# A change to a kernel

A Trainium2 kernel in raw Bass. Each change is traced through the code before it is run; then its result is given, and at the end why.

## The inputs

From the reference program:

~~~python
D_MODEL = 2048
BATCH = 1
SEQ = 256
DEPTH = 1
GRID_W = 64
D_ATTN = D_MODEL // 2
HEAD_DIM = 128
N_ATTN_HEADS = D_ATTN // HEAD_DIM
WIN_R = 8
WIN_C = 16
D_REC = D_MODEL - D_ATTN
REC_BLOCKS = 8
REC_BLOCK_W = D_REC // REC_BLOCKS
CONV_W = 4
C_RG = 8.0
D_IN_PROJ = 3 * D_ATTN + 2 * D_REC
D_FF = -(-8 * D_MODEL // (3 * 256)) * 256
D_PLE = 256
EPS = 1e-6
NEG_INF = -1e9
GLA_HEADS = 4
GLA_DK = 64
GLA_DV = 128
GLA_GATE_RANK = 16
GLA_TAU = 16.0
GLA_CHUNK = 64
DIL_HEADS = 12
DIL_PATTERNS = ((128, 1), (512, 4), (2048, 16))
ROPE_THETA = 500000.0
ROPE_DIM = HEAD_DIM // 4
MASK_VALUE = -1e30
PEER_HEADS = 8
PEER_NKEYS = 128
PEER_NEXPERTS = PEER_NKEYS * PEER_NKEYS
PEER_QDIM = 256
PEER_TOPK = 16
PEER_TOKEN_BLOCK = 128
GLA_QK_W = GLA_HEADS * GLA_DK
GLA_V_W = GLA_HEADS * GLA_DV
DIL_W = DIL_HEADS * HEAD_DIM
MIX_W = GLA_V_W + DIL_W
IN_SPLITS = (GLA_QK_W, GLA_QK_W, GLA_V_W, GLA_GATE_RANK, GLA_GATE_RANK, GLA_V_W, DIL_W, DIL_W, DIL_W)
IN_W = sum(IN_SPLITS)
def setup_inputs(seed=0):
    out = dict(first_inputs(seed))
    for name, value in second_inputs(seed + 1).items():
        if name != "x":
            out[name + "_2"] = value
    return out
def setup_inputs(seed=0):
    import zlib
    import numpy as np
    out = dict(_drawn_inputs(seed))
    spreads = {}
    factors = {'rpb': 4.123,
     'b_rg_a': 8.0,
     'b_rg_i': 8.0,
     'g_attn_out': 3.862,
     'g_rec_out': 3.746,
     'g_mix_post': 2.938,
     'g_ffn_pre': 3.043,
     'g_ffn_post': 3.99,
     'g_ple_pre': 7.586,
     'g_ple_post': 4.067,
     'norm1_g_2': 5.567,
     'gla_up_f_2': 3.262,
     'gla_bias_f_2': 6.991,
     'gla_up_b_2': 3.577,
     'gla_bias_b_2': 7.076,
     'gla_out_g_2': 25.692,
     'q_norm_g_2': 8.0,
     'k_norm_g_2': 8.0,
     'norm2_g_2': 33.68}
    for name, (base, spread) in spreads.items():
        noise = np.random.default_rng([zlib.crc32(name.encode()), seed]).standard_normal(out[name].shape)
        drawn = base * np.exp(spread * noise) if base else spread * noise
        out[name] = jnp.asarray(drawn.astype(out[name].dtype))
    for name, factor in factors.items():
        out[name] = (out[name] * factor).astype(out[name].dtype)
    return out
~~~

## The kernel

This version passes the check below. Parts that the changes do not touch are left out, as marked.

~~~python
import numpy as np
import concourse.bass as bass
from concourse import mybir
from contextlib import ExitStack
F32 = mybir.dt.float32
F32R = mybir.dt.float32r
U32 = mybir.dt.uint32
BF16 = mybir.dt.bfloat16
ALU = mybir.AluOpType
ACT = mybir.ActivationFunctionType
AX = mybir.AxisListType
P = 128
T = 256
TT = T // P
D = 2048
KB = D // P
# ... lines 17 to 19 left out
NCH = 512
# ... lines 21 to 26 left out
NKEY = 128
NT = 192
QT = T - NT
PIECE = 1024
STAGES = [("in1", 80), ("out1", 32), ("ffn", 176), ("down", 88), ("gate", 36), ("in2", 96),
          ("out2", 32), ("query", 32), ("peer_down", 256), ("peer_up", 256)]
ROUND0, _n = {}, 0
for _name, _pieces in STAGES:
    ROUND0[_name] = _n // 4
    _n += _pieces
PIECES = _n
ROUNDS = PIECES // 4
def after(name, pieces):
    return 4 * ROUND0[name] + pieces
# ... lines 41 to 53 left out
def shape_constants():
    c = np.zeros((P, NCONS), np.float32)
    lane = np.arange(P)
    def put(name, a):
        o, w = CONS[name]
        c[:, o:o + w] = np.asarray(a, np.float32).reshape(P, w)
# ... lines 60 to 62 left out
    half = 16
    inv = np.float32(500000.0) ** (-np.arange(half, dtype=np.float32) / np.float32(half))
    ang = (np.arange(T, dtype=np.float32)[:, None] * inv[None, :]).astype(np.float32)
    put("cos", np.cos(ang).reshape(TT, P, half).transpose(1, 0, 2))
    put("sin", np.sin(ang).reshape(TT, P, half).transpose(1, 0, 2))
    put("scan", np.broadcast_to(np.arange(T) % 64 != 0, (P, T)))
# ... lines 69 to 71 left out
    col = np.arange(64)
    start = np.clip(col - 8, 0, 48)
    near = (col[None] >= start[:, None]) & (col[None] < start[:, None] + 16)
    band = np.where(near, 0.0, -1e9)[lane % 64].astype(np.float32)
    q = np.arange(T)
    gap = np.abs(q[:, None] - q[None, :])
    times = (gap <= 64).astype(np.float32) + (gap % 4 == 0) + (gap % 16 == 0)
# ... lines 79 to 85 stand in the diff
        def sem(name):
            return ctx.enter_context(nc.semaphore(name))
        base = -(-nc.sbuf_base // 32) * 32
        ctx.enter_context(nc.sbuf_tensor("whole", [P, (nc.sbuf_top - nc.sbuf_base - 32) // 4], F32))
        def place(name, shape, at, dt=F32):
            return nc.alloc_sbuf_tensor_at(name, shape, dt, offset=base + at)
        cons_sb = place("cons_sb", [P, NCONS], 0)
        cols_sb = place("cols_sb", [P, NCOLS], NCONS * 4)
        X_AT = 8032
        STATS = 320
        small = place("small", [P, STATS], X_AT - 4 * STATS)
        rbc = place("rbc", [P, T], 4608)
        dg = place("dg", [P, TT, P], 5632)
        assert (NCONS + NCOLS) * 4 <= 4608 and 5632 + 1024 <= X_AT - 4 * STATS
        i_t, j_t = (place(n, [P, T], 1024 * k) for k, n in enumerate(("i_t", "j_t")))
# ... lines 101 to 105 left out
        assert 4096 + 1536 * HOTS + 512 <= X_AT
        RING_AT = X_AT + 32768
        W_AT = RING_AT + 40960
        assert base + W_AT + 131072 <= nc.sbuf_usable_end, (base, nc.sbuf_usable_end)
        xx = place("xx", [P, KB, 2, T], X_AT, F32R)
        xh, xl = xx[:, :, 0, :], xx[:, :, 1, :]
        raw = place("raw", [P, 4, PIECE], RING_AT)
        hi = place("hi", [P, 4, PIECE], RING_AT + 16384, F32R)
        lo = place("lo", [P, 2, PIECE], RING_AT + 32768, F32R)
        hx = place("hx", [P, TT, D], W_AT)
        xn = place("xn", [P, TT, D], W_AT + 16384)
# ... lines 117 to 127 left out
        ps = ctx.enter_context(nc.psum_tensor("ps", [P, 8, 512], F32))
        loaded = [sem(f"loaded{k}") for k in range(4)]
        hi_done, unit_used, half_used = sem("hi_done"), sem("unit_used"), sem("half_used")
        lo_done = [sem(f"lo_done{k}") for k in range(4)]
        free_d, free_a = sem("free_d"), sem("free_a")
        x_hi, x_lo = sem("x_hi"), sem("x_lo")
        dch, ach = sem("dve_chain"), sem("act_chain")
# ... lines 135 to 170 left out
        out_stored = sem("out_stored")
# ... lines 172 to 181 left out
        hot_i_done = sem("hot_i_done")
        act_gated = sem("act_gated")
        gate_split = sem("gate_split")
        gated_done, hh_done, hl_done = sem("gated_done"), sem("hh_done"), sem("hl_done")
        fin_done = sem("fin_done")
# ... lines 187 to 193 stand in the diff
        def xr(n):
            return ps[:, 4 + n % 4, 0:XRW]
        t_z0 = place("t_z0", [P, 8, T], Z_AT)
        xc = place("xc", [P, 8, T], Z_AT + 8320)
# ... lines 198 to 216 left out
        sq_sum, sq_one = (place(n, [P, T], A1 + 14336 + 1024 * k)
                          for k, n in enumerate(("sq_sum", "sq_one")))
        y = place("y", [P, TT, D], W_AT + 16384)
        gbc = place("gbc", [P, D], W_AT + 32768)
# ... lines 221 to 249 left out
        GZ = Z_AT + 36864
# ... lines 251 to 262 left out
        wgd = place("wgd", [P, KB, 32], GZ + 28672)
        wgd_h = place("wgd_h", [P, KB, 32], GZ + 28672 + 2048, F32R)
        wgd_l = place("wgd_l", [P, KB, 32], GZ + 28672 + 4096, F32R)
        gd_t = place("gd_t", [32, T], GZ + 28672 + 6400)
        up = place("up", [32, 512], GZ + 28672 + 7424)
# ... lines 268 to 279 left out
        qry_t = place("qry_t", [P, KB, T], W2_AT)
        keys_t = place("keys_t", [P, KB, NKEY], W2_AT + 16384)
        sc_rest = place("sc_rest", [P, 32, NKEY], W2_AT + 24576)
# ... lines 283 to 287 left out
        top_u = place("top_u", [P, 32, 16], R_AT + 2048, U32)
        best = place("best", [P, 16, 16], R_AT + 6144)
        pos = place("pos", [P, 16, 16], R_AT + 7168, U32)
        pos_a = place("pos_a", [P, 16, 16], R_AT + 8192, U32)
        pos_b = place("pos_b", [P, 16, 16], R_AT + 9216, U32)
        route = place("route", [P, 3, 256], R_AT + 12288)
        top_ps = ps[:, 4, :].rearrange("p (n k) -> p n k", k=16)
        top_i = ps[:, 5, :].rearrange("p (n k) -> p n k", k=16)
        pos_f = ps[:, 6, :].rearrange("p (c n) -> p c n", c=2)
        RSUM = 296
# ... lines 298 to 310 stand in the diff
        key_f = place("key_f", [P, 2, QT], TAB_AT + 1536)
        lane = place("lane", [P, 1], TAB_AT + 2048)
        lo_x = place("lo_x", [P, 2, PIECE], X_AT, F32R)
        def lo_up(k):
# ... lines 315 to 328 stand in the diff
        def tokens_of(m):
            return slice(HOTS * m, HOTS * m + HOTS)
        def gated_before(j):
            return 0 if j < GATE0 else HOTS * min(2 * (j - GATE0) + 1, GROUPS)
        hx_end = place("hx_end", [P, TT, D], X_AT + 8192)
        class Chain:
# ... lines 335 to 346 left out
            def link(self, ins):
                self.inc(ins)
                self.wait()
            def enter(self, reg, per):
                self.reg, self.per, self.k = reg, per, 0
            def leave(self, times):
                assert self.k == self.per, (self.k, self.per)
# ... lines 354 to 373 left out
        def _(sp):
            x_in = x.rearrange("(a p) n -> p a n", a=TT)
            def x_part(c):
                f = slice(c * NCH, (c + 1) * NCH)
                sp.dma_start(hx[:, :, f], x_in[:, :, f]).then_inc(got_x[c], 16)
            def first_piece(c):
                sp.dma_start(raw[:, c, :], stream[c]).then_inc(loaded[c], 16)
            sp.dma_start(hx[:, :, 0:T], x_in[:, :, 0:T]).then_inc(got_first_x, 16)
            sp.dma_start(raw[:, 0, 0:NCH], stream[0][:, 0:NCH]).then_inc(got_first, 16)
            sp.dma_start(raw[:, 0, NCH:], stream[0][:, NCH:]).then_inc(loaded[0], 16)
            sp.dma_start(hx[:, :, T:NCH], x_in[:, :, T:NCH]).then_inc(got_x[0], 16)
            first_piece(1)
            x_part(1)
            first_piece(2)
# ... lines 388 to 398 stand in the diff
                    sp.wait_ge(fin_done, n + half[0] + 1)
                    f = slice(c * NCH + half[0] * T, c * NCH + half[1] * T)
                    sp.dma_start(out[tt * P:(tt + 1) * P, f], hx_end[:, tt, f])\
                        .then_inc(out_stored, 16)
            sp.wait_ge(out_stored, 16 * 9)
        @block.gpsimd
        def _(pool):
            def take_lo(i, k, first):
                first_of_all = first and k == 0
                pool.wait_ge(*((first_hi, 1) if first_of_all else (hi_done, i * 4 + (k + 1))))
                for half, used in enumerate((half_used, unit_used)):
                    if first_of_all and half:
                        pool.wait_ge(hi_done, 1)
                    if not (first and k < 2):
                        pool.wait_ge(used, i * 4 + (k - 1))
                    n = slice(half * NCH, (half + 1) * NCH)
                    nc.gpsimd.tensor_tensor(lo[:, k % 2, n], raw[:, k, n],
                                            hi[:, k, n].bitcast(F32), ALU.subtract)\
                        .then_inc(lo_done[k], 1)
            for k in range(4):
                take_lo(0, k, True)
            with pool.Fori(1, UP0) as i:
                for k in range(4):
                    take_lo(i, k, False)
            def up_lo(r):
                pool.wait_ge(hi_done, (UP0 + r) * 4 + 1)
                for half, used in enumerate((half_used, unit_used)):
                    pool.wait_ge(used, (UP0 + r) * 4 - (3 if r else 1))
                    n = slice(half * NCH, (half + 1) * NCH)
                    nc.gpsimd.tensor_tensor(lo_up(0)[:, n], raw[:, 0, n],
                                            hi[:, 0, n].bitcast(F32), ALU.subtract)\
                        .then_inc(lo_done[0], 1)
            def fetch_act(q):
                nc.gpsimd.indirect_dma_start(
# ... lines 433 to 457 stand in the diff
            act.dma_start(cons_sb[:, 0:P], cons[:, 0:P]).then_inc(got_ident, 16)
            act.dma_start(cols_sb[:], cols).then_inc(got_cols, 16)
            act.wait_ge(idle_set, 1)
            nc.scalar.activation(st(WARM), idle[:, 0:1], ACT.Sqrt)
            ahead = set()
            def take_hi(i, k, first=False):
                if isinstance(i, int) and (i, k) in ahead:
                    return
                act.wait_ge(loaded[k], i * 16 + 16)
                if not first:
                    act.wait_ge(unit_used, i * 4 + (k - 3))
                nc.scalar.activation(hi[:, k, :], raw[:, k, :], ACT.Copy).then_inc(hi_done, 1)
# ... lines 470 to 478 left out
            def x_squares(n, c):
# ... lines 480 to 485 left out
                for tt in range(TT):
                    if (n, c, tt) == (4, 3, 1):
                        act.wait_ge(h_new, 16)
                    f = slice(c * NCH, (c + 1) * NCH)
# ... lines 490 to 501 left out
            def norm(n, gain, following):
# ... lines 503 to 507 left out
                else:
# ... lines 509 to 513 left out
                    act.wait_ge(loaded[0], 16)
                    nc.scalar.activation(hi[:, 0, NCH:], raw[:, 0, NCH:], ACT.Copy)\
                        .then_inc(hi_done, 1)
                    act.dma_start(cons_sb[:, P:], cons[:, P:]).then_inc(got_const, 16)
# ... lines 518 to 541 left out
            act.dma_start(wg[:], w_gates).then_inc(got_wg, 16)
            act.dma_start(band_sb[:], band).then_inc(got_wg, 16)
# ... lines 544 to 575 left out
            def bias_load():
                act.wait_ge(gates_done, 4)
                act.dma_start(bias[:], rpb).then_inc(got_bias, 16)
# ... lines 579 to 658 left out
            def first_gain(c):
                f = slice(c * NCH, (c + 1) * NCH)
                act.dma_start(gbc[:, f], gains[0, :, f]).then_inc(got_first_gain[c], 16)
            first_gain(0)
            def post_squares(name):
                ends = OUT1_ENDS if name == "out1" else [22 * (c + 1) for c in range(4)]
                a0 = {"out1": 8, "down": 56}[name]
                def squares(where):
# ... lines 667 to 669 left out
                    for tt in range(TT):
                        if where == 3 and tt == 0:
                            act.wait_ge(last_tt, 1 + (name == "down"))
                        elif where == 3 or tt == 0:
                            act.wait_ge(unit_used, after(name, ends[where]))
# ... lines 675 to 721 left out
            act.dma_start(gbc[:], gains[1]).then_inc(got_gain, 16)
# ... lines 723 to 725 left out
            for c in range(4):
# ... lines 727 to 730 left out
                if c == 3:
                    act.wait_ge(unit_used, after("down", 66 + 3))
                    act.dma_start(p_sb[:], p_t).then_inc(got_ple, 16)
# ... lines 734 to 744 left out
            def sigmoids(c):
                if c < 3:
                    act.wait_ge(unit_used, after("gate", 9 * c + 9))
# ... lines 748 to 751 left out
                for tt in range(TT):
                    if c == 3:
                        act.wait_ge(*((unit_used, after("gate", 35)) if tt else (last_tt, 3)))
# ... lines 755 to 762 left out
            def second_loads():
                act.dma_start(wgd[:], w_gd).then_inc(got_in2, 16)
                act.dma_start(up[:], up_fb).then_inc(got_in2, 16)
                act.dma_start(qkg[:], qk_gain).then_inc(got_in2, 16)
                act.dma_start(qkc[:], qk_cols).then_inc(got_in2, 16)
            for c in range(4):
# ... lines 769 to 772 left out
                for u in range(9 * c + 4, 9 * c + 9):
                    take_hi(r0 + u // 4, u % 4)
                    if u == 8:
                        act.wait_ge(h_new, 8)
                        act.dma_start(gbc[:], gains[2]).then_inc(got_gain, 16)
# ... lines 778 to 809 left out
            def silu_r():
                act.wait_ge(unit_used, after("in2", 24))
# ... lines 812 to 816 left out
            def qk_squares(c):
                act.wait_ge(unit_used, after("in2", 32 + 8 * c))
# ... lines 819 to 845 left out
            def dil_load():
                act.wait_ge(g_pe, 7)
                act.dma_start(dil_sb[:], dil).then_inc(got_dil, 16)
# ... lines 849 to 904 left out
            def expert_gelu(j):
# ... lines 906 to 919 left out
                nc.scalar.activation(to, v[:, NT:T], ACT.Gelu_apprx_tanh).then_inc(free_a, 1)
# ... lines 921 to 971 left out
            act.wait_ge(unit_used, after("peer_up", 0))
            act.dma_start(hx_end[:], spill).then_inc(got_h, 16)
            act.wait_ge(act_gated, 128 - GATE0)
            for r in range(1, UPS):
                for k in range(4):
                    take_hi(UP0 + r, k)
                if r + 1 < UPS:
                    act.wait_ge(unit_used, after("peer_up", 4 * r))
                    hidden_hi(r + 1)
        @block.vector
        def _(dve):
# ... lines 983 to 985 left out
            def x_rest(n, gain, *kbs):
                for kb in kbs:
                    dve.wait_ge(x_hi, 16 * BUILD[n] + kb + 1)
                    V.scalar_tensor_tensor(out=xl[:, kb, :], in0=tr_slot(kb % 8),
                                           scalar=col(gain, kb), in1=xh[:, kb, :].bitcast(F32),
                                           op0=ALU.mult, op1=ALU.subtract).then_inc(x_lo, 1)
            def x_scale(n, rows):
# ... lines 993 to 1007 left out
                dve.wait_ge(rr_done, rows + 1)
                V.tensor_copy(rbc[:], ps[:, 4, 0:T]).then_inc(rbc_done, 1)
                dve.wait_ge(rbc_done, rows + 1)
# ... lines 1011 to 1017 left out
            def first_block(name, b):
                if b < 3:
                    dve.wait_ge(first_done, 3 * ("in1", "ffn", "in2", "query").index(name) + b + 1)
                else:
                    dve.wait_ge(unit_used, after(name, 8))
            def block_sum(b, to):
                if b < 4:
                    first_block("in1", b)
                else:
                    dve.wait_ge(unit_used, after("in1", 2 * b + 2))
# ... lines 1028 to 1096 left out
            def v_copy(c):
                dve.wait_ge(unit_used, after("in1", 40 + 8 * c))
# ... lines 1099 to 1216 left out
            def mo_lo(branch, blocks):
                src, to, kb0 = ((xc, xrec, 8), (attn_t, xx, 0))[branch]
                for n in blocks:
                    dve.wait_ge(mo_ready, 3 + n // 2 if branch else 1 + n // 4)
                    dve.wait_ge(x_hi, 16 + 8 * branch + n + 1)
                    V.scalar_tensor_tensor(out=to[:, n, 1, :], in0=src[:, n, :],
                                           scalar=col("g_mo", kb0 + n),
                                           in1=to[:, n, 0, :].bitcast(F32), op0=ALU.mult,
                                           op1=ALU.subtract).then_inc(x_lo, 1)
# ... lines 1226 to 1296 left out
            def post_chunks(name, n):
                for c in range(3):
                    dve.wait_ge(got_gain if n else got_first_gain[c], 16)
                    dve.wait_ge(free_a, {"out1": 8, "down": 56}[name] + c + 1)
# ... lines 1301 to 1348 left out
            def hidden(f, s, first=False):
                if first:
                    first_block("ffn", 2 * f)
                else:
                    dve.wait_ge(unit_used, f * 4 + after("ffn", 2))
# ... lines 1354 to 1360 left out
                else:
                    dve.wait_ge(unit_used, f * 4 + after("ffn", 4))
# ... lines 1363 to 1373 left out
                V.tensor_tensor(hid_l[:, bass.ds(f, 1), :].rearrange("p a t -> p (a t)")
# ... lines 1375 to 1377 left out
                                ALU.subtract).then_inc(free_d, 1)
# ... lines 1379 to 1387 left out
            for c in range(4):
# ... lines 1389 to 1391 left out
                for tt in range(TT):
                    dve.wait_ge(sig_done, 2 * c + tt + 1)
                    if c == 3:
                        dve.wait_ge(*((unit_used, after("gate", 36)) if tt else (emb_tt, 1)))
# ... lines 1396 to 1446 left out
            def n_copy(n, to):
                dve.wait_ge(unit_used, after("in2", 16 + 8 * n))
# ... lines 1449 to 1533 left out
            def states(d):
                dve.wait_ge(g_pe, 5 + d)
                for n in range(3):
                    c = n if d == 0 else 3 - n
                    for half in range(2):
                        at, m = inc_at(d, c, half), 2 * d + half
                        for hd in range(2):
                            rows = slice(64 * hd, 64 * hd + 64)
# ... lines 1542 to 1591 left out
            for kb in range(4):
                dve.wait_ge(x_hi, 80 + kb + 1)
                V.scalar_tensor_tensor(out=xg[:, kb, 1, :], in0=tr_slot(kb), scalar=col("g_gla", kb),
                                       in1=xg[:, kb, 0, :].bitcast(F32), op0=ALU.mult,
                                       op1=ALU.subtract).then_inc(x_lo, 1)
            k_copy(2)
            n_copy(8, lambda tt: vn[:, tt, 0:NCH])
            def head_out2(h):
                dve.wait_ge(x_hi, 80 + 4 + h + 1)
                V.tensor_tensor(xq[:, h, 1, :], ps[:, 7, 0:T], xq[:, h, 0, :].bitcast(F32),
                                ALU.subtract).then_inc(x_lo, 1)
# ... lines 1603 to 1616 left out
            for c in range(4):
                for tt in range(TT):
                    if c == 3 and tt == 0:
                        dve.wait_ge(last_tt, 4)
                    elif c == 3 or tt == 0:
                        dve.wait_ge(unit_used, after("out2", (15, 16, 24, 32)[c]))
# ... lines 1623 to 1633 left out
            V.tensor_scalar(st(MS, 2), st(SS, 2), 1.0 / D, EPS, ALU.mult, ALU.add).then_inc(ms_done, 1)
# ... lines 1635 to 1654 left out
            for b in range(KB):
                if b < 4:
                    first_block("query", b)
                else:
                    dve.wait_ge(unit_used, after("query", 2 * b + 2))
                V.tensor_reduce(qry_t[:, b, :], both_sums(b % 4), AX.X, ALU.add)\
                    .then_inc(free_d, 1)
            def early_sums(*js):
                for j in js:
                    dve.wait_ge(unit_used, after("peer_down", 2 * j + 2))
# ... lines 1665 to 1749 left out
            lanes = key_f[:].rearrange("p c q -> p (c q)")
# ... lines 1751 to 1760 left out
            V.tensor_tensor(gate_t[:, :, 1], ps[:, 6, 0:T], gate_t[:, :, 0].bitcast(F32),
                            ALU.subtract).then_inc(routed, 1)
# ... lines 1763 to 1781 left out
            def block_sums(j):
                dve.wait_ge(unit_used, after("peer_down", 2 * j + 2))
# ... lines 1784 to 1788 left out
            def gate_tokens(m):
# ... lines 1790 to 1798 left out
                v = gm[:, j:NKEY, tokens_of(m)].rearrange("p j t -> p t j")
                V.tensor_reduce(v, both[:, :, j:NKEY], AX.X, ALU.add)
# ... lines 1801 to 1803 left out
            def hidden_lo(r):
                dve.wait_ge(hh_done, r + 1)
                j, to = 4 * r % NKEY, hg[:, r % 2]
                V.tensor_tensor(to[:, :, 0:P], gm[:, j:j + 4, 0:P],
                                to[:, :, P:2 * P].bitcast(F32), ALU.subtract)
                V.tensor_tensor(to[:, :, P + NT:3 * P], gm[:, j:j + 4, P:NT],
                                to[:, :, 2 * P:P + NT].bitcast(F32), ALU.subtract)\
                    .then_inc(hl_done, 1)
            def slot_tables():
                for s in range(2):
                    to, of = slice(QT * s, QT * (s + 1)), slice(P + QT * s, P + QT * (s + 1))
                    i_s, j_s, g_s = (route[QT:P, c, of] for c in range(3))
                    chain.inc(V.scalar_tensor_tensor(out=key_f[to, 0], in0=j_s, scalar=float(NKEY),
                                                     in1=i_s, op0=ALU.mult, op1=ALU.add))
                    chain.inc(V.scalar_tensor_tensor(out=key_f[to, 1], in0=i_s, scalar=float(NKEY),
# ... lines 1819 to 1827 stand in the diff
            one_hots(1)
            for b in range(GROUPS // 2):
                block_sums(GATE0 + b)
                if 2 * b + 2 < GROUPS:
# ... lines 1832 to 1837 left out
            for j in range(GATE0 + GROUPS // 2, NKEY):
                block_sums(j)
                gate_block(j)
                if j == 104:
                    slot_tables()
                if j in (112, 114):
# ... lines 1844 to 1877 stand in the diff
                v = hx_end[:, tt, c * NCH:(c + 1) * NCH]
                if tt:
                    link(V.tensor_tensor(v[0:QT], ps[0:QT, b, :], v[0:QT], ALU.add))
                    V.tensor_tensor(v[0:QT], ps[QT:P, b, :], v[0:QT], ALU.add).then_inc(fin_done, 1)
                    return
# ... lines 1883 to 1906 stand in the diff
                    dve.wait_ge(unit_used, after("peer_up", 128))
# ... lines 1908 to 1914 stand in the diff
        @block.tensor
        def _(pe):
            M = nc.tensor
            def exact(out_ap, a, b, n, start, stop):
# ... lines 1919 to 1921 left out
            def ready(i, k, half):
                pe.wait_ge(lo_done[k], i * 2 + (half + 1))
# ... lines 1924 to 1930 left out
            def t_block(i, k0, bank, short=False, between=None):
                if short:
                    M.matmul(ps[:, bank, 0:P], ident_2, ident_2, start=True, stop=True)
                for half in range(2):
# ... lines 1935 to 1938 left out
                    for four in range(2):
                        for j in range(4 * four, 4 * four + 4):
                            kb = 8 * half + j
                            wide(kb, bank, hi[:, k, j * P:(j + 1) * P], kb == 0)
                            if j % 4 == 0:
                                ready(i, k, four)
                            ins = rest(kb, bank, lo[:, k % 2, j * P:(j + 1) * P], kb == KB - 1)
                        ins.then_inc((half_used, unit_used)[four], 1)
            def turn_for(n, q, meanwhile=None):
                if q:
                    turn(n, range(2 * q + 2, min(2 * q + 4, KB)))
# ... lines 1950 to 1954 left out
            def first_blocks(i, n, rows, freed=0):
                for q in range(7):
# ... lines 1957 to 1963 left out
                    for j in range(2):
# ... lines 1965 to 1974 left out
                        ins.then_inc((half_used, unit_used)[j], 1)
# ... lines 1976 to 1978 left out
                for b in range(4):
                    if rows is not None and b == 2:
                        pe.wait_ge(got_const, 16)
                        pe.wait_ge(dg_done, rows + 1)
# ... lines 1983 to 1986 left out
                    for j in range(2):
# ... lines 1988 to 1991 left out
                        elif b == 3:
                            ins.then_inc((half_used, unit_used)[j], 1)
            def n_piece(i, k, pair, kb0, first, last, a=None, in_turn=None, between=None):
                ah, al = a or (xh, xl)
                rounded(i, k)
                for j in range(2):
# ... lines 1998 to 2020 left out
                    of_rest(1).then_inc((half_used, unit_used)[j], 1)
# ... lines 2022 to 2220 left out
            def embedding(c, u):
# ... lines 2222 to 2225 left out
                elif c == 1:
                    pe.wait_ge(x_lo, 16 * BUILD[2] + KB)
# ... lines 2228 to 2263 left out
            def scores_in_chunks():
                pe.wait_ge(g_dve, 4)
                for d in range(2):
                    for tt in range(TT):
                        for h in range(4):
                            rows, m = slice(64 * (h % 2), 64 * (h % 2) + 64), 2 * d + h // 2
# ... lines 2270 to 2281 left out
            def increments(d):
                pe.wait_ge(g_dve, 6 + d)
                for n in range(3):
                    c = n if d == 0 else 3 - n
                    rows = slice(64 * (c % 2), 64 * (c % 2) + 64)
# ... lines 2287 to 2290 left out
            def gla_out():
                pe.wait_ge(g_dve, 8)
                for tt in range(TT):
                    for h in range(4):
                        bank, at_ = 4 + 2 * tt + h % 2, (h // 2) * P
                        rows = slice(64 * (h % 2), 64 * (h % 2) + 64)
# ... lines 2297 to 2462 left out
            def up_piece(r, slot, k, half, first=False, last=False):
# ... lines 2464 to 2468 left out
                for n in range(2):
                    if first and half == 0:
                        pe.wait_ge(down_summed, 127 + n)
                    elif first and n == 0:
                        pe.wait_ge(acc_read, 1)
# ... lines 2474 to 2476 left out
                    if last:
# ... lines 2478 to 2482 left out
                        exact(a, (h_a, l_a), (w_h, w_l), NCH, False, True)\
                            .then_inc(bank_done if half else (half_used, unit_used)[n], 1)
# ... lines 2485 to 2489 left out
                    M.matmul(b[0:QT], h_b, w_l, start=False, stop=False)
                    M.matmul(a, h_a, w_l, start=False, stop=False)\
                        .then_inc((half_used, unit_used)[n], 1)
# ... lines 2493 to 2498 left out
            with pe.Fori(1, 15) as i:
# ... lines 2500 to 2502 left out
            with pe.Fori(17, 31) as i:
                up_pair(i, 1)
            up_pair(31, 1, last=True)
def pieces_t(w, blocks):
    w = w.reshape(2, 8, P, -1, P)[:, :, :, blocks]
    return w.transpose(3, 0, 2, 1, 4).reshape(-1, P, PIECE)
def pieces_first(w, blocks):
    w = w.reshape(8, 2, P, -1, P)[:, :, :, blocks]
    return w.transpose(0, 2, 1, 3, 4).reshape(-1, P, PIECE)
def pieces_n(w, first, chunks):
    w = w[:, first:first + chunks * NCH].reshape(-1, 2, P, chunks, NCH)
    return w.transpose(3, 0, 2, 1, 4).reshape(-1, P, PIECE)
def pieces_two(w):
    w = w[:, 0:2 * NCH].reshape(-1, 2, P, 2, NCH)
    return w.transpose(0, 3, 2, 1, 4).reshape(-1, P, PIECE)
def pieces_in_turn(w, order):
    w = w.reshape(-1, 2, P, 4, NCH).transpose(0, 3, 2, 1, 4)
    return np.stack([w[q, c] for q, c in order]).reshape(-1, P, PIECE)
def lay_out(x, p, g_mix_pre, w_in, rpb, conv_w, conv_b, w_rg_a, b_rg_a, w_rg_i, b_rg_i, lam,
# ... lines 2522 to 2524 left out
            k_norm_g_2, w_out_2, norm2_g_2, peer_w_query_2, peer_sub_keys_2, peer_down_2,
            peer_up_2):
    c, band, dil = shape_constants()
    win, win2 = w_in[0], w_in_2[0]
    gate_up = np.stack([pieces_t(w_ffn_gate[0], np.arange(FB)).reshape(FB, 2, P, PIECE),
# ... lines 2530 to 2536 stand in the diff
        pieces_in_turn(w_out[0], [(q, c) for q in range(4, 8) for c in range(2)] + [
            (0, 0), (0, 1), (1, 0), (1, 1), (2, 0), (3, 0), (2, 1), (3, 1)]),
        pieces_n(w_out[0], 2 * NCH, 2),
        pieces_first(np.concatenate([w[0][:, f * P:(f + 1) * P] for f in range(2)
                                     for w in (w_ffn_gate, w_ffn_up)], 1), np.arange(4)),
        gate_up[2:].reshape(-1, P, PIECE), pieces_n(w_ffn_down[0], 0, 4),
        np.concatenate([pieces_n(w_ple_proj[0], 0, 3)[:, None],
                        pieces_n(w_ple_gate[0], 0, 3).reshape(3, 8, P, PIECE)], 1).reshape(-1, P, PIECE),
        pieces_n(w_ple_gate[0], 3 * NCH, 1), pieces_n(w_ple_proj[0], 3 * NCH, 1),
        pieces_first(win2[:, 0:512], np.arange(4)),
# ... lines 2547 to 2555 stand in the diff
                   gla_out_g_2, conv_w, conv_b, b_rg_a, b_rg_i, lam, gla_bias_f_2, gla_bias_b_2)
    col_, row = np.arange(64), np.arange(4)
    gap = col_[None, :] - col_[:, None] + 15
    wide = rpb[0][:, (row[None, :] - row[:, None] + 7)[:, :, None, None],
                  np.clip(gap, 0, 30)[None, None]]
    wide = np.where((gap >= 0) & (gap <= 30), wide, np.zeros((), rpb.dtype))
    wide = wide.transpose(1, 3, 0, 2, 4).reshape(TT, P, HEADS1, T).transpose(1, 2, 0, 3)
    up_fb = np.zeros((32, 512), np.float32)
    up_fb[0:16, 0:256] = gla_up_f_2[0]
    up_fb[16:32, 256:512] = gla_up_b_2[0]
# ... lines 2566 to 2571 stand in the diff
        "dil": dil,
        "x": x[0],
        "rpb": wide,
        "w_gates": np.concatenate([w_rg_a[0].reshape(16, P, P), w_rg_i[0].reshape(16, P, P)])
        .transpose(1, 0, 2),
        "gains": gains,
        "p_t": p[0, 0].T.reshape(2, P, T).transpose(1, 0, 2),
        "w_gd": win2[:, 1024:1056].reshape(KB, P, 32).transpose(1, 0, 2),
        "up_fb": up_fb,
# ... lines 2581 to 2583 left out
        "sub_keys": peer_sub_keys_2[0].transpose(3, 0, 1, 2).reshape(P, KB, NKEY),
    }
def kernel(**inputs):
# ... lines 2587 to 2591 left out
    for name, a in laid.items():
        a = np.ascontiguousarray(a)
        arrays[f"in_{name}"] = a
        args[name] = nc.dram_tensor(f"in_{name}", a.shape, mybir.dt.from_np(a.dtype),
                                    kind="ExternalInput").ap()
    spill = nc.dram_tensor("spill", [P, TT, D], F32).ap()
    side_acts = nc.dram_tensor("side_acts", [P, NKEY, QT], F32).ap()
    out = nc.dram_tensor("out", [T, D], F32, kind="ExternalOutput").ap()
    build(nc, spill=spill, side_acts=side_acts, out=out, **args)
    r = run_bass_kernel_spmd(nc, [arrays], core_ids=[0])
    return r.results[0]["out"].reshape(1, T, D)
~~~

## The check

Each version is built for the chip and then run in the instruction-level simulator with its race detector on. The run must end, and the outputs must be finite and agree with the reference within bounds. A version can fail by a data race, a semaphore race, a deadlock, NaN or inf, wrong values, a read of memory that it has not written, or a refusal by the build. The simulator fills memory that was never written with NaN and refuses most reads of bytes that still belong to an earlier tile.

## Change 1, to the kernel above

~~~diff
--- before.py
+++ after.py
@@ -79,7 +79,7 @@
     times = times.reshape(TT, P, T).transpose(1, 0, 2).astype(np.float32)
     dil = np.stack([np.where(times == 0, -1e30, 0.0), times], 1).astype(np.float32)
     return c, band, dil
-def build(nc, stream, cols, cons, band, dil, x, rpb, w_gates, gains, p_t, w_gd, up_fb,
+def build(nc, stream, up_rows, cols, cons, band, dil, x, rpb, w_gates, gains, p_t, w_gd, up_fb,
           qk_gain, qk_cols, sub_keys, spill, side_acts, out):
     ctx = ExitStack()
     with ctx:
@@ -187,7 +187,7 @@
         side_stored = [sem(f"side_stored{g}") for g in range(4)]
         slots_ready = sem("slots_ready")
         got_act = [sem(f"got_act{g}") for g in range(8)]
-        got_row = [sem(f"got_row{b}") for b in range(5)]
+        got_row = [sem(f"got_row{b}") for b in range(3)]
         row_used, acc_read = sem("row_used"), sem("acc_read")
         block = ctx.enter_context(nc.Block())
         XRW = 260
@@ -298,13 +298,12 @@
         gm = place("gm", [P, NKEY, NT], W_AT)
         F_AT = W_AT + NKEY * NT * 4
         hg = place("hg", [P, 2, 4, 3 * P], F_AT, F32R)
-        rows_in = [place(f"row{b}", [P, PIECE], at) for b, at in enumerate(
-            [F_AT + 12288 + 4096 * b for b in range(3)] +
-            [X_AT + 24576 + 4096 * b for b in range(2)])]
+        rows_in = [place(f"row{b}", [P, D], at) for b, at in enumerate(
+            [F_AT + 12288, F_AT + 20480, X_AT + 24576])]
         SIDE = 16
         side = place("side", [P, SIDE, QT], F_AT + 24576)
         TAB_AT = F_AT + 28672
-        row_up = place("row_up", [P, 2, QT], TAB_AT, U32)
+        row_up = place("row_up", [P, QT], TAB_AT, U32)
         row_act = place("row_act", [P, QT], TAB_AT + 512, U32)
         gate_q, act_q, coef = (place(n, [P, QT], TAB_AT + 768 + 256 * k)
                                for k, n in enumerate(("gate_q", "act_q", "coef")))
@@ -315,14 +314,26 @@
             return lo[:, k, :] if k < 2 else lo_x[:, k - 2, :]
         UP0 = ROUND0["peer_up"]
         UPS = 64
+        HQ = QT // 2
         def rows_at(r):
-            if 3 <= r < 31:
-                return range((r - 3) * QT // 28, (r - 2) * QT // 28)
-            if 33 <= r < 63:
-                return range(QT + (r - 33) * QT // 30, QT + (r - 32) * QT // 30)
+            if 4 <= r < 31:
+                return range((r - 4) * HQ // 27, (r - 3) * HQ // 27)
+            if 33 <= r < 62:
+                return range(HQ + (r - 33) * HQ // 29, HQ + (r - 32) * HQ // 29)
             return range(0)
-        def accum(n):
-            return ps[:, (4, 0)[n // QT]:(4, 0)[n // QT] + 2, :].rearrange("p b n -> p (b n)")
+        def acts_at(r):
+            if r < 3:
+                return range(4 * (r - 1), 4 * r)
+            if r < 23:
+                return range(8 + (r - 3) * 24 // 20, 8 + (r - 2) * 24 // 20)
+            if r < 53:
+                return range(HQ + (r - 23) * HQ // 30, HQ + (r - 22) * HQ // 30)
+            return range(0)
+        def made_by_pool(r, k):
+            return k == 0 and r % 2 == 0
+        def accum(q):
+            b = 0 if q // HQ else 4
+            return ps[:, b:b + 4, :].rearrange("p b n -> p (b n)")
         GATE0 = 48
         GROUPS = NT // HOTS
         iota_ps = ps[:, 7, 0:P]
@@ -388,11 +399,18 @@
             first_piece(3)
             x_part(2)
             x_part(3)
-            with sp.Fori(1, ROUNDS) as i:
+            with sp.Fori(1, UP0) as i:
                 for k in range(4):
                     sp.wait_ge(lo_done[k], i * 2)
                     sp.dma_start(raw[:, k, :], stream[bass.ds(i * 4 + k, 1)].rearrange(
                         "a p n -> p (a n)")).then_inc(loaded[k], 16)
+            for half in range(2):
+                with sp.Fori(0, UPS // 2) as i:
+                    for k in range(4):
+                        sp.wait_ge(lo_done[k], i * 2 + 2 * (UP0 + half * UPS // 2))
+                        sp.dma_start(raw[:, k, :], up_rows[
+                            bass.ds(i * 4 + k, 1), :, half * PIECE:(half + 1) * PIECE].rearrange(
+                            "a p n -> p (a n)")).then_inc(loaded[k], 16)
             for n, b in enumerate((0, 1, 2, 3, 6, 4, 7, 5)):
                 tt, c = out_part(b)
                 for half in ((0, 2),) if n < 7 else ((0, 1), (1, 2)):
@@ -433,25 +451,25 @@
                     act_q[:, q:q + 1], None, side_acts.rearrange("i j (t a) -> (i j t) a", a=1),
                     bass.IndirectOffsetOnAxis(ap=row_act[:, q:q + 1], axis=0))\
                     .then_inc(got_act[q // 8], 16)
-            def fetch_row(n):
-                b = n % 5
-                if n >= 5:
-                    pool.wait_ge(row_used, n - 4)
+            def fetch_row(q):
+                if q >= 3:
+                    pool.wait_ge(row_used, q - 2)
                 nc.gpsimd.indirect_dma_start(
-                    rows_in[b][:], None, stream.rearrange("a p n -> (a p) n"),
-                    bass.IndirectOffsetOnAxis(ap=row_up[:, n // QT, n % QT:n % QT + 1], axis=0))\
-                    .then_inc(got_row[b], 16)
+                    rows_in[q % 3][:], None, up_rows.rearrange("j p n -> (j p) n"),
+                    bass.IndirectOffsetOnAxis(ap=row_up[:, q:q + 1], axis=0))\
+                    .then_inc(got_row[q % 3], 16)
             up_lo(0)
             pool.wait_ge(slots_ready, 1)
             for g in range(4):
                 pool.wait_ge(side_stored[g], 16 * 8)
             pool.wait_ge(unit_used, after("peer_up", 0))
             for r in range(1, UPS):
-                for q in range(4 * (r - 1), min(4 * r, QT)):
+                for q in acts_at(r):
                     fetch_act(q)
-                for n in rows_at(r + 1):
-                    fetch_row(n)
-                up_lo(r)
+                for q in rows_at(r + 1):
+                    fetch_row(q)
+                if made_by_pool(r, 0):
+                    up_lo(r)
         @block.scalar
         def _(act):
             chain = Chain(act, ach)
@@ -1819,9 +1837,7 @@
                                                      in1=j_s, op0=ALU.mult, op1=ALU.add))
                     chain.inc(V.tensor_copy(gate_q[to], g_s))
                 chain.wait()
-                for h in range(2):
-                    V.tensor_scalar(row_up[:, h], key_f[:, 0],
-                                    float((4 * UP0 + h * NKEY) * P), None, ALU.add)
+                V.tensor_copy(row_up[:], key_f[:, 0])
                 V.tensor_scalar(row_act[:], key_f[:, 1], float(QT), lane[:, 0:1], ALU.mult,
                                 ALU.add).then_inc(slots_ready, 1)
             one_hots(0)
@@ -1844,34 +1860,34 @@
                     hidden_lo((j - 112) // 2)
             chain.wait()
             def up_lo(r, k):
+                if made_by_pool(r, k):
+                    return
                 dve.wait_ge(hi_done, (UP0 + r) * 4 + (k + 1))
                 if r == 0 and k > 1:
                     dve.wait_ge(unit_used, after("peer_down", 255))
-                for half, used in enumerate((half_used, unit_used)):
-                    if r or k < 2:
-                        dve.wait_ge(used, (UP0 + r) * 4 + (k - 3 if r else k - 1))
-                    n = slice(half * NCH, (half + 1) * NCH)
-                    V.tensor_tensor(lo_up(k)[:, n], raw[:, k, n], hi[:, k, n].bitcast(F32),
-                                    ALU.subtract).then_inc(lo_done[k], 1)
-            def add_row(n):
-                dve.wait_ge(got_row[n % 5], 16 * (n // 5 + 1))
-                c = coef[:, n % QT:n % QT + 1]
-                if n % QT == 0:
-                    V.tensor_scalar(accum(n), rows_in[n % 5][:], c, None, ALU.mult)\
+                if r or k < 2:
+                    dve.wait_ge(unit_used, (UP0 + r) * 4 + (k - 3 if r else k - 1))
+                V.tensor_tensor(lo_up(k), raw[:, k, :], hi[:, k, :].bitcast(F32), ALU.subtract)\
+                    .then_inc(lo_done[k], 2)
+            def add_row(q):
+                dve.wait_ge(got_row[q % 3], 16 * (q // 3 + 1))
+                c = coef[:, q:q + 1]
+                if q % HQ == 0:
+                    V.tensor_scalar(accum(q), rows_in[q % 3][:], c, None, ALU.mult)\
                         .then_inc(row_used, 1)
                     return
-                dve.wait_ge(row_used, n)
-                V.scalar_tensor_tensor(out=accum(n), in0=rows_in[n % 5][:], scalar=c, in1=accum(n),
+                dve.wait_ge(row_used, q)
+                V.scalar_tensor_tensor(out=accum(q), in0=rows_in[q % 3][:], scalar=c, in1=accum(q),
                                        op0=ALU.mult, op1=ALU.add).then_inc(row_used, 1)
             def coefs(g):
                 dve.wait_ge(got_act[g], 16 * 8)
                 f = slice(8 * g, 8 * g + 8)
                 link(V.tensor_tensor(coef[:, f], act_q[:, f], gate_q[:, f], ALU.mult))
             def add_rows_sum(half):
-                dve.wait_ge(row_used, QT * (half + 1))
-                v = hx_end[QT:P, 1, half * PIECE:(half + 1) * PIECE]
-                link(V.tensor_tensor(v, accum(QT * half)[QT:P], v, ALU.add))
-                V.tensor_tensor(v, accum(QT * half)[0:QT], v, ALU.add).then_inc(acc_read, 1)
+                dve.wait_ge(row_used, HQ * (half + 1))
+                v = hx_end[QT:P, 1, :]
+                link(V.tensor_tensor(v, accum(HQ * half)[QT:P], v, ALU.add))
+                V.tensor_tensor(v, accum(HQ * half)[0:QT], v, ALU.add).then_inc(acc_read, 1)
                 dve.wait_ge(acc_read, half + 1)
             def add_residual(b, parts=1):
                 tt, c = out_part(b)
@@ -1883,24 +1899,24 @@
                 for k in range(parts):
                     f = slice(k * NCH // parts, (k + 1) * NCH // parts)
                     V.tensor_tensor(v[:, f], ps[:, b, f], v[:, f], ALU.add).then_inc(fin_done, 1)
-            for k in range(1, 4):
+            for k in range(4):
                 up_lo(0, k)
             for r in range(1, UPS):
                 rows = list(rows_at(r))
-                if r % 2 == 1 and 3 <= r < 19:
-                    coefs((r - 3) // 2)
+                for q in rows:
+                    if q % 8 == 0:
+                        coefs(q // 8)
                 if r == 31:
                     dve.wait_ge(got_h, 16)
                     add_rows_sum(0)
+                up_lo(r, 0)
                 up_lo(r, 1)
-                for n in rows[0:1]:
-                    add_row(n)
+                for q in rows[0:1]:
+                    add_row(q)
                 up_lo(r, 2)
-                for n in rows[1:2]:
-                    add_row(n)
                 up_lo(r, 3)
-                for n in rows[2:]:
-                    add_row(n)
+                for q in rows[1:]:
+                    add_row(q)
                 if r + 1 < UPS:
                     hidden_lo(r + 1)
                 if r == 32:
@@ -1908,7 +1924,8 @@
                     for b in range(4):
                         add_residual(b)
                     chain.wait()
-            add_rows_sum(1)
+                if r == 62:
+                    add_rows_sum(1)
             for n, b in enumerate((6, 4, 7, 5)):
                 dve.wait_ge(bank_done, n + 1)
                 add_residual(b, 2 if b == 5 else 1)
@@ -2530,7 +2547,6 @@
                         pieces_t(w_ffn_up[0], np.arange(FB)).reshape(FB, 2, P, PIECE)], 1)
     rest = np.concatenate([win2[:, 512:1024], win2[:, 1056:]], 1)
     down = peer_down_2[0].reshape(P, NKEY, 2, 8, P).transpose(1, 2, 4, 3, 0)
-    up = peer_up_2[0].reshape(P, NKEY, 2, PIECE).transpose(2, 1, 0, 3)
     stream = np.concatenate([
         pieces_first(win, np.arange(24, 28)), pieces_t(win, np.r_[28:40]), pieces_n(win, 2048, 2),
         pieces_t(win, np.stack([np.arange(8), np.arange(8, 16)], 1).reshape(-1)),
@@ -2547,9 +2563,8 @@
         pieces_n(rest, 0, 11), pieces_two(w_out_2[0]),
         pieces_n(w_out_2[0], 2 * NCH, 2),
         pieces_first(peer_w_query_2[0], np.arange(4)),
-        pieces_t(peer_w_query_2[0], np.arange(4, KB)), down.reshape(-1, P, PIECE),
-        up.reshape(-1, P, PIECE)])
-    assert stream.shape[0] == PIECES
+        pieces_t(peer_w_query_2[0], np.arange(4, KB)), down.reshape(-1, P, PIECE)])
+    assert stream.shape[0] == 4 * ROUND0["peer_up"]
     def columns(*vectors):
         return np.concatenate([v.reshape(-1, P) for v in vectors]).T
     cols = columns(g_mix_pre, g_ffn_pre, g_ple_pre, norm1_g_2, norm2_g_2, g_attn_out, g_rec_out,
@@ -2566,6 +2581,7 @@
     gains = np.stack([np.broadcast_to(g[0], (P, D)) for g in (g_mix_post, g_ffn_post, g_ple_post)])
     return {
         "stream": stream,
+        "up_rows": peer_up_2[0].reshape(P, NKEY, D).transpose(1, 0, 2),
         "cols": cols,
         "cons": c,
         "band": band,
~~~

### Trace

1. Hunks in order.
- `build` gains the DRAM input `up_rows`.
- `got_row` goes from 5 semaphores to 3.
- `rows_in` becomes three `[P, D]` buffers at F_AT+12288, F_AT+20480 and X_AT+24576. `row_up` becomes `[P, QT]`.
- `HQ` = 32, `rows_at`, `acts_at` and `made_by_pool` are new or changed. `accum` now takes four PSUM banks.
- SP: the ring loop stops at `UP0`; two loops of 32 rounds load column halves of `up_rows` into `raw`, gated on `lo_done`.
- Pool: new fetch order; `up_lo` only for even r.
- DVE: `row_up` is a copy; `up_lo` is one instruction with increment 2; `add_row`, `add_rows_sum`, the coefficient timing and the place of `add_rows_sum(1)` change.
- Host: the up weights leave `stream` and become `up_rows`, laid out (j, p, D).

2. Counts. The pieces before peer_up are 80+32+176+88+36+96+32+32+256 = 828, so UP0 = 207 and the assert `4 * ROUND0["peer_up"]` = 828 matches. `i * 4 + k` runs over 0..127 for each half. The old order (half, j, i, n) equals the new slices `half * PIECE:(half + 1) * PIECE`. The SP waits are 2·207 at the first round, 2·239 at the start of half 1 and 2·270 at the last, each being the total from all earlier rounds. `loaded[k]` still gains 16 per round. The load side closes.

3. Row indices. `key_f[:, 0]` is j·128+i, and `up_rows.rearrange("j p n -> (j p) n")` has that row number. The largest is 16383, exact in fp32. `row_up` takes 256 bytes, below `row_act` at +512. Closed.

4. Does a row buffer overlap live data? `hg` ends at F_AT+12288. Row 1 covers F_AT+20480..28672, while `side` is at F_AT+24576..28672, so they overlap. Before any fetch Pool runs `for g in range(4): pool.wait_ge(side_stored[g], 16 * 8)`, the full count of 32 side stores, so those reads have landed. Row 2 ends at X_AT+32768 = RING_AT and starts where `hx_end` ends (X_AT+8192+16384). It occupies the same bytes as the two old buffers. Closed by the `side_stored` waits.

5. `up_lo` on DVE. Unit u = (207+r)·4+k reuses the buffer of u−4 and needs `unit_used` ≥ u−3, which is `k - 3`. For r = 0 and k = 1 it needs u−1, also given. Is dropping `half_used` safe? The unit's first half precedes the matmul that raises `unit_used`, and the Trainium skill's tensor-engine page states that matmuls start and complete in program order. Increment 2 satisfies both PE waits, i·2+1 and i·2+2, only after the whole write. Closed.

6. `lo_done[0]` has two incrementers: DVE at odd r, Pool at even r. Can they overlap? Pool at r=2 waits for `hi_done` of that round. That needs `loaded[0]`, which needs SP's wait on `lo_done[0]` ≥ 2·(207+2), which includes DVE's increment for r=1. The reverse direction is alike. The writes to `lo[:, 0]` are also separated by `unit_used`. Closed.

7. Schedules. `rows_at`: r=4 gives range(0,1), r=30 gives range(30,32), r=33 gives range(32,33), r=61 gives range(62,64). `acts_at`: r=1 0..3, r=2 4..7, r=22 ends at 32, r=52 ends at 64. Groups 0 to 7 are complete at Pool rounds 2, 9, 16, 22, 30, 37, 45 and 52. DVE first needs them at 4, 11, 18, 25, 33, 41, 48 and 55. All are earlier.

8. Deadlock through `pool.wait_ge(row_used, q - 2)`? At Pool r=29 the rows of round 30 are 30 and 31; q=31 needs `row_used` ≥ 29, so row 28 must be used. Row 28 is consumed by DVE by round 28. For even r, DVE's rows in round r follow `up_lo(r, 1..3)`, which need at most `unit_used` = (207+r)·4, not unit (r,0). Thus DVE does not need Pool's pending `up_lo(r)` to free the rows. For q=32 the wait is 30, already met. Closed.

9. PSUM. For q < 32, `accum` uses banks 4..7; for q ≥ 32, banks 0..3. PE's first product into half 1 waits `acc_read` ≥ 1, raised after `add_rows_sum(0)` read all four banks, and the n=1 products follow in PE order. DVE drains banks 0..3 at r=32 after `unit_used` reaches `after("peer_up", 128)`, before row 32 overwrites them at r=33. The instruction has one PSUM input and one SBUF input. Closed, as far as the printed lines show.

10. Meaning of the sums. Formerly set 0 held all 64 expert rows per partition for columns 0..1023 and was finished before those columns were released. Now each set holds 32 expert rows per partition over all 2048 columns: `v = hx_end[QT:P, 1, :]`. Does set 1 still precede the output of columns 0..1023?

11. Follow it. At r=32 DVE runs `for b in range(4): add_residual(b)`, which brings `fin_done` to 4. These banks are half 0 of peer_up, hence columns 0..1023 for both token tiles, including tt=1. Set 1 starts only at r=33. It is added by `if r == 62: add_rows_sum(1)`, writing partitions 64..127 of `hx_end[:, 1, :]`, columns 0..1023 included.

12. What holds SP back? Its program order: the outputs come after the load loop. The last load, round 63 k=3, waits `lo_done[3]` ≥ 2·(207+63) = 540. That is met when DVE's `up_lo(62, 3)` finishes. SP then meets `sp.wait_ge(fin_done, n + half[0] + 1)`, thresholds 1, 2, 3, 4 for n = 0..3, all satisfied since r=32. It issues DMAs reading `hx_end[:, tt, f]` with all 128 partitions, tt=1 included.

13. DVE's order in round 62 is `up_lo(62, 3)`, no rows (`rows_at(62)` is empty), `hidden_lo(63)`, then `add_rows_sum(1)`. The sum comes after the last increment SP needs. No semaphore for its completion reaches SP: `acc_read` is waited on by DVE and PE, and `fin_done` is already 4. The SP wait and issue lines are printed in one piece with the hunk, so no hidden wait sits there.

14. Step 11's accesses are therefore unordered: SP's DMA reads of `hx_end[64:128, 1, 0:1024]` against the two in-place adds by DVE. They also fall close in time, right after `up_lo(62, 3)`. If the DMA wins, the last 64 tokens lack 32 of their experts' rows in those columns. For banks 6, 4, 7, 5 the residual adds after the loop raise `fin_done` later than `add_rows_sum(1)`, so columns 1024..2047 are ordered.

15. Ranking. The missing order exists on every schedule, because `fin_done` reached 4 thirty rounds before the second sum. Wrong values depend on who wins and would come later. The forecast is a data race on `hx_end` between an output DMA on SP and `add_rows_sum(1)` on DVE.

Verdict before the run: it fails with a data race (chance of passing: 7 in 100).

### Result

The version failed with a data race.

~~~text
RaceCondition: Single-core race (core 0)
READ(hx_end_159) without proper synchronization with prior op WRITE(hx_end_159) which is DVE instruction #2441, but this READ is only synchronized with DVE instructions through #2438. The current op is SDMA packets on HWDGE queue of SP (qSPDynamicHW) engines 0,1,2,3,4,5,6,7,8,9,10,11,12,13,14,15 (#1092 on engine 0).
Prior Instruction I-10256 : DVE TensorTensor wait:S[row_used]>=64 out=[dt.float32@hx_end_159_set+264192:[[4096, 64], [1, 2048]]] in=[dt.float32@ps_set+262144:[[4096, 64], [1, 2048]], dt.float32@hx_end_159_set+264192:[[4096, 64], [1, 2048]]] op=AluOpType.add  update:S[dve_chain]++1
Current Instruction I-312 :  SP DMACopy wait:S[fin_done]>=3 out=[dt.float32@out_set+262144:[[2048, 128], [1, 512]]] in=[dt.float32@hx_end_159_set+2048:[[4096, 128], [1, 512]]] queue=qSPDynamicHW mode=Copy oob_is_err=True cce_op=AluOpType.bypass single_packet=False ant_dge_precooked=True  update:S[out_stored]+=16
~~~

## Trying a fix

Steps 11 to 14 found this. Instruction I-10256, which waits for `row_used` >= 64, is the first add of `add_rows_sum(1)`. I-312 is SP's store of token tile 1, columns 0..511, whose wait `fin_done` >= 3 counts nothing from that sum.

~~~diff
--- before.py
+++ after.py
@@ -415,4 +415,6 @@
                 tt, c = out_part(b)
                 for half in ((0, 2),) if n < 7 else ((0, 1), (1, 2)):
+                    if tt:
+                        sp.wait_ge(acc_read, 2)
                     sp.wait_ge(fin_done, n + half[0] + 1)
                     f = slice(c * NCH + half[0] * T, c * NCH + half[1] * T)
~~~

The second increment of `acc_read` sits on the last add of `add_rows_sum(1)`, issued only after the linked first add has completed, so SP's reads of tile 1 follow both. All loads are issued before the stores, so DVE needs nothing behind the new wait and no deadlock arises. The count ends at exactly 2. The message came near the end of the run; what remains is a fault in the last rounds or in the final values. Chance of passing: 90 in 100.

The patched version passed the check.

The run confirms that the store of tile 1's columns 0 to 511 lacked order after `add_rows_sum(1)`; it does not show what a chip would do, since the patched version was not run on one. The patch cures the fault and keeps the sets of 32 expert rows per partition. It orders slightly more than the fault needs: partitions 0 to 63 of tile 1's columns 0 to 1023, which that sum never writes, also wait for it.

## Why change 1 failed

A store must be ordered after another engine's last write of its bytes, by its own wait or by an earlier one on the engine that issues it; the check's race detector applies this. In the passing kernel the set for columns 0 to 1023 was added at r == 31, ahead of the residual adds that raise `fin_done`, so that count covered it.

A chip would be exposed too: the Trainium skill's overview calls the engines independent, with unsynced access to the same memory a real hazard.

The trace in hindsight. Steps 11 to 13 decided it, and they hold.

Step 14 is false in "lack 32 of their experts' rows": `add_rows_sum(1)` adds both partition halves, `[QT:P]` and `[0:QT]`, each holding 32 rows, so losing the whole sum costs 64 rows per token.

Step 8 is false in saying that DVE's rows in an even round follow `up_lo(r, 1..3)`: the first row, `rows[0:1]`, follows only `up_lo(r, 1)` and comes before `up_lo(r, 2)`. Its conclusion stands, since that row needs even less.

The other counts recompute: 828 pieces, 207, 540, and the group rounds in step 7. The result confirms the missing order for the tt = 1 copy of columns 0 to 511; the copy of columns 512 to 1023 likely had the same fault, but is not named. Step 9 leaned partly on left-out PE lines; the patched version's pass supports it in the simulator only.

To carry over. When a change moves the last write of some bytes, or widens it to more columns, recheck every copy that reads those bytes: where another engine writes them, a wait at or before the copy on its issuing engine must count an increment that comes once the new last write has completed.
